# A change to a kernel

A Trainium2 kernel in Tile for eight cores. Each change is traced through the code before it is run; then its result is given, and at the end why.

## The inputs

From the reference program:

~~~python
D_MODEL = 1024
BATCH = 1
SEQ = 512
DEPTH = 2
CHUNK = 64
Q_BLOCK = 128
N_A_LAYERS = DEPTH // 2
N_B_LAYERS = DEPTH - N_A_LAYERS
CONV_WIDTH = 31
D_FF = 4 * D_MODEL
N_HEADS = 8
QK_NOPE_DIM = 128
QK_ROPE_DIM = 64
QK_HEAD_DIM = QK_NOPE_DIM + QK_ROPE_DIM
V_HEAD_DIM = 128
Q_LORA_RANK = 384
KV_LORA_RANK = 256
ROPE_BASE = 10000.0
RMS_EPS = 1e-6
LN_EPS = 1e-5
kernel_name = "yoco_conformer_conv_mla_hybrid"
_drawn_inputs = setup_float32
def setup_float32(seed: int = 0) -> dict:
    key = jax.random.key(0)
    ks = jax.random.split(key, 40)
    f32 = jnp.float32
    def nrm(k, shape, fan_in):
        return jax.random.normal(k, shape, f32) * (fan_in ** -0.5)
    def gain(k, shape):
        return 1.0 + 0.1 * jax.random.normal(k, shape, f32)
    def bias(k, shape):
        return 0.02 * jax.random.normal(k, shape, f32)
    D = D_MODEL
    return {
        "x": jax.random.normal(ks[0], (BATCH, SEQ, D), f32),
        "mix_pre_g": gain(ks[1], (DEPTH, D)),
        "mix_post_g": gain(ks[2], (DEPTH, D)),
        "ffn_pre_g": gain(ks[3], (DEPTH, D)),
        "ffn_post_g": gain(ks[4], (DEPTH, D)),
        "w_ff1": nrm(ks[5], (DEPTH, D, D_FF), D),
        "w_ff2": nrm(ks[6], (DEPTH, D_FF, D), D_FF),
        "conv_w_pw1": nrm(ks[7], (N_A_LAYERS, D, 2 * D), D),
        "conv_b_pw1": bias(ks[8], (N_A_LAYERS, 2 * D)),
        "conv_w_dw": nrm(ks[9], (N_A_LAYERS, CONV_WIDTH, D), CONV_WIDTH),
        "conv_b_dw": bias(ks[10], (N_A_LAYERS, D)),
        "conv_ln_g": gain(ks[11], (N_A_LAYERS, D)),
        "conv_ln_b": bias(ks[12], (N_A_LAYERS, D)),
        "conv_w_pw2": nrm(ks[13], (N_A_LAYERS, D, D), D),
        "conv_b_pw2": bias(ks[14], (N_A_LAYERS, D)),
        "mla_w_dq": nrm(ks[15], (N_B_LAYERS, D, Q_LORA_RANK), D),
        "mla_q_norm_g": gain(ks[16], (N_B_LAYERS, Q_LORA_RANK)),
        "mla_w_uq": nrm(ks[17], (N_B_LAYERS, Q_LORA_RANK, N_HEADS * QK_HEAD_DIM), Q_LORA_RANK),
        "mla_w_o": nrm(ks[18], (N_B_LAYERS, N_HEADS * V_HEAD_DIM, D), N_HEADS * V_HEAD_DIM),
        "kv_in_g": gain(ks[19], (D,)),
        "kv_w_dkv": nrm(ks[20], (D, KV_LORA_RANK), D),
        "kv_norm_g": gain(ks[21], (KV_LORA_RANK,)),
        "kv_w_kr": nrm(ks[22], (D, QK_ROPE_DIM), D),
        "kv_w_uk": nrm(ks[23], (KV_LORA_RANK, N_HEADS * QK_NOPE_DIM), KV_LORA_RANK),
        "kv_w_uv": nrm(ks[24], (KV_LORA_RANK, N_HEADS * V_HEAD_DIM), KV_LORA_RANK),
    }
def setup_float32(seed=0):
    import zlib
    import numpy as np
    out = dict(_drawn_inputs(seed))
    spreads = {}
    factors = {'conv_b_pw1': 2.948, 'conv_ln_b': 2.856, 'mla_q_norm_g': 3.893}
    for name, (base, spread) in spreads.items():
        noise = np.random.default_rng([zlib.crc32(name.encode()), seed]).standard_normal(out[name].shape)
        drawn = base * np.exp(spread * noise) if base else spread * noise
        out[name] = __import__('jax').numpy.asarray(drawn.astype(out[name].dtype))
    for name, factor in factors.items():
        out[name] = (out[name] * factor).astype(out[name].dtype)
    return out
def setup_inputs():
    return {k: jnp.asarray(v).astype(jnp.bfloat16) for k, v in setup_float32(0).items()}
~~~

## The kernel

This version passes the check below. Parts that the changes do not touch are left out, as marked.

~~~python
import numpy as np
import ml_dtypes
from concourse import mybir, bass
from concourse.libnrt import PhysicalAddress, get_dma_mask_from_physical, logical_to_physical_core_id
BF = mybir.dt.bfloat16
F32 = mybir.dt.float32
AF = mybir.ActivationFunctionType
OP = mybir.AluOpType
GRP = [list(range(8))]
ALL8 = ("core_a", "core_b", "hbm")
NARM = 128
RMS_EPS = 1e-6
LN_EPS = 1e-5
def input_shard_spec():
    return {
        "w_ff1": (None, None, "hbm"),
        "w_ff2": (None, "hbm", None),
        "conv_w_dw": (None, None, ALL8),
        "conv_b_dw": (None, ALL8),
        "mla_w_uq": (None, None, "hbm"),
        "mla_w_o": (None, "hbm", None),
        "kv_w_uk": (None, "hbm"),
        "kv_w_uv": (None, "hbm"),
    }
def peers(arm):
    base = arm.logical - arm.logical % 8
    rank = arm.logical % 8
    node = arm.node_id_4
    out = []
    for r in range(8):
        ph = logical_to_physical_core_id(base + r, node, trn_type="TRN2")
        pa = PhysicalAddress.from_phys(ph, node_id=node)
        out.append((r, ph, pa.rid, pa.pnc, get_dma_mask_from_physical(arm.pa.phys, ph)))
    return rank, out
def eight(m):
    bits = [e for e in range(16) if m >> e & 1]
    return sum(1 << e for e in bits[-8:])
C_C, C_S, C_SEL, C_CT, C_ST, C_MR, C_QI = 0, 64, 128, 192, 320, 448, 960
C_PM = 1088
C_W = 1090
def core_tables():
# ... lines 42 to 44 left out
    C = np.concatenate([cos, cos], 1)
    S = np.concatenate([-sin, sin], 1)
# ... lines 47 to 66 left out
def kernel(tc, ins, outs):
    nc = tc.nc
    V, A, G, T = nc.vector, nc.scalar, nc.gpsimd, nc.tensor
# ... lines 70 to 72 left out
    with tc.manual_schedule(), tc.sbuf_pool(name="sb", bufs=1) as pool, tc.sbuf_pool(name="wts", bufs=4) as wp, \
            tc.psum_pool(name="ps", bufs=8) as pp:
        def bank():
            return pp.tile([128, 512], F32, name="bk", tag="bk")
        def tbank():
            return pp.tile([128, 8, 128], BF, name="bk", tag="bk")
        def t8():
            return pool.tile([128, 4096], BF, name="t8", tag="t8", bufs=2)[:]
        def small(name, w=1):
            return pool.tile([128, w], F32, name=name)
        ex_u = pool.tile([128, 8, 128], BF, name="ex_u")
        ex_f = [[pool.tile([128, (768, 256)[h]], BF, name=f"ex_f{l}{h}") for h in range(2)] for l in range(2)]
        ex_o = [pool.tile([128, (768, 256)[h]], BF, name=f"ex_o{h}") for h in range(2)]
        ex_l = pool.tile([128, 3, 8, 64], BF, name="ex_l")
        ex_h = [pool.tile([128, 3, 512], BF, name=f"ex_h{h}") for h in range(2)]
        scr_w = pool.tile([128, 512], BF, name="scr_w")
# ... lines 89 to 91 left out
        def warm(n, w=512, b=None):
            wb = bank() if b is None else b
            for _ in range(n):
                T.matmul(wb[:, 0:w], scr_w[:, 0:128], scr_w[:, 0:w], start=True, stop=True)
        warm(8)
        shared = [ex_u[:], ex_l[:], ex_h[0][:], ex_h[1][:]] + [t[:] for l in ex_f for t in l] + [t[:] for t in ex_o]
        chain, held = [], []
        def after(i, f):
            tc.add_manual_dep(i.ins, f.ins.name,
                              mybir.DependencyInfo(mybir.DependencyClass.Sync, mybir.DependencyReason.DATA), reason="order")
        def hold(f):
            held.append(f)
        def load(dst, src, depth=4):
            i = nc.sync.dma_start(out=dst, in_=src)
            while held:
                after(i, held.pop())
            if len(chain) >= depth:
                tc.add_manual_dep(i.ins, chain[-depth].name,
                                  mybir.DependencyInfo(mybir.DependencyClass.Sync, mybir.DependencyReason.DATA),
                                  reason="queue depth")
            chain.append(i.ins)
        def tiny(dst, src):
            nc.sync.dma_start(out=dst, in_=src)
        ident = pool.tile([128, 128], BF, name="ident")
        xt = t8().rearrange("p (t d) -> p t d", t=4)
        RA_MP = 0
        R_MP, R_FP, R_KV, R_LG, R_LB, R_QN, R_KN = 0, 8, 24, 32, 40, 48, 51
        vecsA = pool.tile([8, 128], BF, name="vecsA")
        vecs1 = pool.tile([3, 128], BF, name="vecs1")
        vecsT = pool.tile([31, 128], BF, name="vecsT")
        vecsB = pool.tile([53, 128], BF, name="vecsB")
        nc.sync.dma_start(out=xt[:, 0, :], in_=x[0, 0:128, :])
        A.dma_start(out=vecsA[:], in_=ins["mix_pre_g"][0].rearrange("(k c) -> k c", c=128))
        A.dma_start(out=ident[:], in_=ident_d[:, :])
        A.dma_start(out=vecsT[:], in_=ins["conv_w_dw"][0])
# ... lines 127 to 130 left out
        G.dma_start(out=vecs1[0:2, :],
                    in_=ins["conv_b_pw1"][0].rearrange("(s c) -> s c", s=2)[:, bass.ds(gpid * 128, 128)])
        wpw1 = pool.tile([128, 2048], BF, name="t4", tag="t4", bufs=1)[:].rearrange("p (k c) -> p k c", k=8)
# ... lines 134 to 136 left out
        tab = pool.tile([128, C_W], BF, name="tab")
        x_own = pool.tile([128, 1024], BF, name="x_own")
        bpw2 = pool.tile([1, 1024], BF, name="bpw2")
        wpw2 = [wp.tile([128, 4, 1024], BF, name="w2", tag="w2") for _ in range(2)]
# ... lines 141 to 147 left out
        gbr = pool.tile([128, 1024], BF, name="gbr")
# ... lines 149 to 155 left out
        def load_gb(name, src):
            gb[name] = pool.tile([128, 1024], BF, name="gb", tag="gb", bufs=2)
            load(gb[name][:], src.partition_broadcast(128))
        load_gb("mpost0", ins["mix_post_g"][0])
        w1c, w2c = [[], []], [[], []]
        def load_w1(l, c, k0=0, k1=8):
            if k0 == 0:
                w1c[l].append(wp.tile([128, 8, 512], BF, name="w1", tag="w1"))
            w = w1c[l][c]
            src = ins["w_ff1"][l, :, c * 512:(c + 1) * 512].rearrange("(k p) c -> p k c", p=128)
            for k in range(k0, k1, 2):
                load(w[:, k:k + 2, :], src[:, k:k + 2, :])
        def load_w2(l, c, k0=0, k1=4):
            if k0 == 0:
                w2c[l].append(wp.tile([128, 4, 1024], BF, name="w2", tag="w2"))
            src = ins["w_ff2"][l, c * 512:(c + 1) * 512, :].rearrange("(k p) c -> p k c", p=128)
            for k in range(k0, k1):
                load(w2c[l][c][:, k, :], src[:, k, :])
        load_w1(0, 0)
        with tc.collective(replica_groups=GRP, shared_outs=shared, sems=10) as cc:
            def pair_send(sends):
                for arm in tc.SwitchCoreId([mybir.EngineType.Pool], n=NARM):
                    rank, ps = peers(arm)
                    r, ph, rid, pnc, m = ps[rank ^ 1]
                    for dst, src, sem in sends:
                        cc.remote_dma(dst[:], src[:], remote_sem=sem, pid=pnc, routing_id=rid, dma_engine_mask=m)
                for dst, src, sem in sends:
                    cc.wait_inc(sem, 16, acquire=[dst[:]])
            tsw = small("tsw", 2)
            V.memset(tsw[:], 1.0)
            def act_set(f):
                A.activation(tsw[:, 0:1], tsw[:, 1:2], f)
            mh = small("mh")
            V.memset(mh[:], -0.5)
            ones = pool.tile([128, 128], BF, name="ones")
            V.memset(ones[:], 1.0)
            onesD = pool.tile([128, 128], BF, name="onesD")
            V.memset(onesD[:, 0:64], 1.0 / 1024)
            V.memset(onesD[:, 64:128], -1.0 / 1024)
            up = pool.tile([128, 544], BF, name="up")
            V.memset(up[:, 0:32], 0.0)
            scr = pool.tile([128, 1024], BF, name="scr")
            scr2 = pool.tile([128, 1024], BF, name="scr2")
            def rsq(dst, src, scale, eps, w=1):
                tmp = pool.tile([128, w], F32, name="rsqt", tag="rsqt", bufs=4)
                V.tensor_scalar(tmp[:], src, scale, eps, OP.mult, OP.add)
                G.tensor_tensor(dst, tmp[:], mh[:], OP.pow)
            ident32 = pool.tile([128, 32], BF, name="ident32")
# ... lines 204 to 211 left out
            tapb = pool.tile([128, 31], BF, name="tapb")
            diag = pool.tile([128, 31, 32], BF, name="diag")
# ... lines 214 to 217 left out
            us = pool.tile([128, 8, 128], BF, name="us")
            crs = [pool.tile([128, 512], BF, name=f"crs{r}") for r in range(4)]
            xb = {}
            def xtrans(t):
                bs = xb[t] = [tbank()] if t < 3 else [tbank(), tbank()]
                for k in (range(8) if t < 3 else (4, 5, 6, 7, 0, 1, 2, 3)):
                    T.transpose(bs[k // 4 % len(bs)][:, k, :], xt[:, t, k * 128:(k + 1) * 128], ident[:])
            def gain_evac(t, k0, k1, b):
                V.tensor_tensor(xT[:, k0:k1, t * 128:(t + 1) * 128], b[:, k0:k1, :],
                                vA[:, RA_MP + k0:RA_MP + k1].unsqueeze(2).broadcast_to([128, k1 - k0, 128]), OP.mult)
            def xsq(t):
                A.activation(scr[:], xt[:, t, :], AF.Square, accum_out=ssq[:, t:t + 1])
            def xrs(t):
                rsq(rs[:, t:t + 1], ssq[:, t:t + 1], 1.0 / 1024, RMS_EPS)
            rdg = pool.tile([128, 4, 128], BF, name="rdg")
            def rdiag(t):
                V.tensor_scalar(rdg[:, t, :], ident[:], rs[:, t:t + 1], None, OP.mult)
            Rb = pool.tile([128, 512], F32, name="Rb")
            def rrow(hf):
                b = bank()
                for t in (2 * hf, 2 * hf + 1):
                    T.matmul(b[:, (t % 2) * 128:(t % 2 + 1) * 128], ones[:], rdg[:, t, :], start=True, stop=True)
                A.activation(Rb[:, hf * 256:hf * 256 + 256], b[:, 0:256], AF.Copy)
            pb1 = {}
            def pw1(hf, s):
                b = pb1[hf, s] = bank()
                for k in range(8):
                    T.matmul(b[:, 0:256], wpw1[:, k, s * 128:(s + 1) * 128], xT[:, k, hf * 256:hf * 256 + 256],
                             start=(k == 0), stop=(k == 7))
            ths = {}
            def glu_gate(hf):
                th = ths[hf] = pool.tile([128, 256], F32, name="th", tag="th", bufs=2)
                V.tensor_tensor(th[:], pb1[hf, 1][:, 0:256], Rb[:, hf * 256:hf * 256 + 256], OP.mult)
            def glu_sig(hf):
                A.activation(ths[hf][:], ths[hf][:], AF.Tanh, bias=bgH[:], scale=0.5)
                A.activation(ths[hf][:], ths[hf][:], AF.Copy, bias=0.5, scale=0.5)
            ats = {}
            def glu_out(hf, step):
                if step == 0:
                    ats[hf] = pool.tile([128, 256], F32, name="at", tag="at", bufs=2)
                    V.tensor_tensor(ats[hf][:], pb1[hf, 0][:, 0:256], Rb[:, hf * 256:hf * 256 + 256], OP.mult)
                else:
                    V.scalar_tensor_tensor(up[:, 30 + hf * 256:286 + hf * 256], ats[hf][:], v1[:, 0:1], ths[hf][:],
                                           OP.add, OP.mult)
            cr = []
            def conv():
                cr.extend(bank() for _ in range(4))
                for q in range(8):
                    for c in range(4):
                        j = q * 4 + c
                        if j > 30:
                            continue
                        for r in range(4):
                            T.matmul(cr[r][32 * c:32 * c + 32, :], diag[32 * r:32 * r + 32, j, :],
                                     up[32 * r:32 * r + 32, j:j + 512], start=(q == 0), stop=(j + 4 > 30),
                                     skip_group_check=True, tile_position=(32 * r, 32 * c))
            def conv_evac():
                for r in range(4):
                    if r % 2 == 0:
                        V.tensor_copy(crs[r][:], cr[r][:])
                    else:
                        A.activation(crs[r][:], cr[r][:], AF.Copy)
# ... lines 280 to 350 left out
            dgg = pool.tile([128, 8, 128], BF, name="dgg")
# ... lines 352 to 362 left out
            qrT = [pool.tile([128, 2, 128], BF, name=f"qrT{i}") for i in range(2)]
            latr = [pool.tile([128, 512], BF, name=f"latr{i}") for i in range(2)]
# ... lines 365 to 371 left out
            mr2 = pool.tile([128, 2], BF, name="mr2")
            mrow = pool.tile([128, 128], BF, name="mrow")
# ... lines 374 to 378 left out
            warm(6)
            cc.wait_inc(cc.sems[0], 16, acquire=[ex_u[:]])
            ub = ex_u
            sq = pool.tile([128, 8, 128], BF, name="sq")
# ... lines 383 to 395 left out
            dgl = pool.tile([128, 128], BF, name="dg", tag="dg", bufs=2)
# ... lines 397 to 403 left out
            rln = pool.tile([128, 128], BF, name="rln")
            V.tensor_copy(rln[:], rl_p[:, 0:128])
            warm(2)
            yn = pool.tile([128, 8, 128], BF, name="yn")
            sl = pool.tile([128, 8, 128], BF, name="sl")
            tn = pool.tile([128, 8, 128], BF, name="tn")
# ... lines 410 to 431 left out
            wdq = pool.tile([128, 8, 384], BF, name="wdq")
            wuq = pool.tile([128, 3, 768], BF, name="wuq")
            wuv = pool.tile([128, 2, 512], BF, name="wuv")
            tw = t8()
            wkv = tw[:, 0:2560].rearrange("p (k c) -> p k c", k=8)
            wuk = tw[:, 2560:3584].rearrange("p (k c) -> p k c", k=2)
            load_w2(0, 2)
            load(wkv[:, :, 0:256], ins["kv_w_dkv"][:, :].rearrange("(k p) c -> p k c", p=128))
            load(wkv[:, :, 256:320], ins["kv_w_kr"][:, :].rearrange("(k p) c -> p k c", p=128))
            load_w2(0, 3)
            dsrc = ins["mla_w_dq"][0].rearrange("(k p) c -> p k c", p=128)
            for k in (4, 6, 0, 2):
                load(wdq[:, k:k + 2], dsrc[:, k:k + 2])
            usrc = ins["mla_w_uq"][0].rearrange("(k p) c -> p k c", p=128)
            load(wuk[:], ins["kv_w_uk"][:, :].rearrange("(k p) c -> p k c", p=128))
            load_gb("fpost0", ins["ffn_post_g"][0])
            wo = t8().rearrange("p (k c) -> p k c", k=4)
            osrc = ins["mla_w_o"][0].rearrange("(k p) c -> p k c", p=128)
            wq4 = wuq[:].rearrange("p k (h c) -> p k h c", h=4)
            uqr = pool.tile([128, 3, 4, 64], BF, name="uqr")
            uqs = pool.tile([128, 3, 4, 64], BF, name="uqs")
            ukT = pool.tile([128, 4, 256], BF, name="ukT")
            class Post:
                def __init__(self, name, m, h_in, g, e2):
                    self.name, self.m, self.h_in, self.g, self.e2 = name, m, h_in, g, e2
                    self.st = small(name + "s", 8)
                    self.mg = pool.tile([128, 1024], BF, name="mg", tag="mg", bufs=2)
                    self.hT = None
                def square(self, i):
                    b, c0, w = self.m[i]
                    A.activation(scr[:, c0:c0 + w], b, AF.Square, accum_out=self.st[:, i:i + 1])
                def gain(self, i):
                    b, c0, w = self.m[i]
                    V.tensor_tensor(self.mg[:, c0:c0 + w], b, gb[self.g][:, c0:c0 + w], OP.mult)
                def acc(self, i):
                    st = self.st
                    V.tensor_scalar(st[:, 4 + i:5 + i], st[:, i:i + 1], 1.0 / 1024, self.e2 if i == 0 else st[:, 3 + i:4 + i],
                                    OP.mult, OP.add)
                def early(self):
                    self.square(0)
                    self.gain(1)
                    self.square(1)
                    self.acc(0)
                    self.gain(0)
                    self.acc(1)
                def last(self):
                    i, st = len(self.m) - 1, self.st
                    self.square(i)
                    A.activation(st[:, 3:4], st[:, i:i + 1], AF.Sqrt, bias=st[:, 3 + i:4 + i], scale=1.0 / 1024)
                    self.gain(i)
                    V.reciprocal(st[:, 7:8], st[:, 3:4])
                def base(self):
                    self.hT = [bank(), bank()]
                    for k in range(8):
                        T.matmul(self.hT[k // 4][:, (k % 4) * 128:(k % 4 + 1) * 128], self.h_in[:, k * 128:(k + 1) * 128], ident[:],
                                 start=(k % 4 == 0), stop=False, skip_group_check=True)
                def trans(self):
                    dg = pool.tile([128, 128], BF, name="dg", tag="dg", bufs=2)
                    V.tensor_scalar(dg[:], ident[:], self.st[:, 7:8], None, OP.mult)
                    for k in (4, 5, 6, 7, 0, 1, 2, 3):
                        T.matmul(self.hT[k // 4][:, (k % 4) * 128:(k % 4 + 1) * 128], self.mg[:, k * 128:(k + 1) * 128], dg[:],
                                 start=False, stop=True, skip_group_check=True)
                def evac(self, name, row, engs):
                    hT = pool.tile([128, 8, 128], BF, name="hT", tag="hT", bufs=2)
                    if row is not None:
                        def vg(k0, k1):
                            q = self.hT[k0 // 4][:].rearrange("p (k c) -> p k c", k=4)
                            V.tensor_tensor(hT[:, k0:k1, :], q[:, k0 % 4:k0 % 4 + k1 - k0, :],
                                            vT[:, row + k0:row + k1].unsqueeze(2).broadcast_to([128, k1 - k0, 128]), OP.mult)
                        def ag(k):
                            A.activation(hT[:, k, :], self.hT[k // 4][:, (k % 4) * 128:(k % 4 + 1) * 128], AF.Copy,
                                         scale=vT[:, row + k:row + k + 1])
                        ag(4)
                        vg(6, 8)
                        ag(5)
                        vg(0, 3)
                        ag(3)
                        return hT
                    for i in range(2):
                        o_ = hT[:, i * 4:i * 4 + 4, :].rearrange("p k c -> p (k c)")
                        if engs[i] == "V":
                            V.tensor_copy(o_, self.hT[i][:])
                        else:
                            A.activation(o_, self.hT[i][:], AF.Copy)
                    return hT
                def new_h(self, hs=(0, 1)):
                    if 0 in hs:
                        self.h = pool.tile([128, 1024], BF, name="hn", tag="hn", bufs=3)
                    hn = self.h
                    for h in hs:
                        ss = slice(h * 512, h * 512 + 512)
                        V.scalar_tensor_tensor(hn[:, ss], self.mg[:, ss], self.st[:, 7:8], self.h_in[:, ss], OP.mult, OP.add)
                    return hn
                def base_last(self):
                    self.hb = bank()
                    T.matmul(self.hb[:], ident[:], self.h_in[:, 512:1024], start=True, stop=False, skip_group_check=True)
                def new_h_last(self):
                    hn = pool.tile([128, 1024], BF, name="hn", tag="hn", bufs=3)
                    dg = pool.tile([128, 128], BF, name="dg", tag="dg", bufs=2)
                    V.tensor_scalar(dg[:], ident[:], self.st[:, 7:8], None, OP.mult)
                    T.matmul(self.hb[:], dg[:], self.mg[:, 512:1024], start=False, stop=True, skip_group_check=True)
                    V.scalar_tensor_tensor(hn[:, 0:512], self.mg[:, 0:512], self.st[:, 7:8], self.h_in[:, 0:512], OP.mult, OP.add)
                    A.activation(hn[:, 512:1024], self.hb[:], AF.Copy)
                    return hn
                def stat(self, name):
                    st = small(name, 3)
                    for h in range(2):
                        A.activation(scr[:, h * 512:h * 512 + 512], self.h[:, h * 512:h * 512 + 512], AF.Square,
                                     accum_out=st[:, (0, 2)[h]:(1, 3)[h]])
                    V.tensor_scalar(st[:, 1:2], st[:, 0:1], 1.0 / 1024, RMS_EPS, OP.mult, OP.add)
                    V.tensor_scalar(st[:, 1:2], st[:, 2:3], 1.0 / 1024, st[:, 1:2], OP.mult, OP.add)
                    return st
            def evac_out(ps, engs):
                sb = pool.tile([128, sum(w for _, w in ps)], BF, name=f"sb{len(ps)}", tag=f"sb{len(ps)}", bufs=2)
                o = 0
                for (b, w), e in zip(ps, engs):
                    if e == "V":
                        f = V.tensor_copy(sb[:, o:o + w], b)
                    else:
                        f = A.activation(sb[:, o:o + w], b, AF.Copy)
                    o += w
                return sb, f
            def pair_add(ps, ex):
                o = 0
                for b, w in ps:
                    T.matmul(b, ident[:], ex[:, o:o + w], start=False, stop=True, skip_group_check=True)
                    o += w
            def out_banks():
                bs = [bank(), bank(), bank()]
                pa = [(bs[0][:], 512), (bs[1][:, 0:256], 256)]
                pb = [(bs[2][:, 0:256], 256)]
                return pa, pb, [(bs[0][:], 0, 512), (bs[1][:, 0:256], 512, 256), (bs[2][:, 0:256], 768, 256)]
            def ffn(l, P0, hT, sems):
# ... lines 565 to 568 left out
                r = pool.tile([128, 16, 128], BF, name="r", tag="r")
                for c in range(4):
                    b = bank()
                    KF = (4, 6, 7, 5, 0, 1, 2, 3)
# ... lines 573 to 576 left out
                    for k, jj in seq:
                        T.matmul(b[:, jj * 128:(jj + 1) * 128], w1c[l][c][:, k, jj * 128:(jj + 1) * 128], hT[:, k, :],
                                 start=(k == 4 and (c > 0 or jj == 0)), stop=(k == 3), skip_group_check=(c == 0))
                    rr = pool.tile([128, 512], F32, name="rr", tag="rr", bufs=2)
                    A.activation(rr[:], b[:], AF.Relu)
                    V.tensor_tensor(r[:, c * 4:c * 4 + 4, :].rearrange("p k c -> p (k c)"), rr[:], rr[:], OP.mult)
                pa, pb, pieces = out_banks()
                P1 = Post(f"pf{l}", pieces, h, f"fpost{l}", e2[:])
                for j in range(16):
                    T.matmul(pa[0][0], r[:, j, :], w2c[l][j // 4][:, j % 4, 0:512], start=(j == 0), stop=(j == 15))
                    T.matmul(pa[1][0], r[:, j, :], w2c[l][j // 4][:, j % 4, 512:768], start=(j == 0), stop=(j == 15))
                if l == 0:
                    for k in range(8):
                        V.tensor_scalar(wkv[:, k, :], wkv[:, k, :], vT[:, R_KV + k:R_KV + k + 1], None, OP.mult)
                    for k in (4, 5, 6, 7, 0, 1, 2, 3):
                        (V if k >= 4 else G).tensor_scalar(wdq[:, k, :], wdq[:, k, :], vT[:, R_MP + k:R_MP + k + 1], None, OP.mult)
                sa, _ = evac_out(pa, "VA")
                if l == 0:
                    for k in range(2):
                        V.tensor_scalar(wuk[:, k, :], wuk[:, k, :], vT[:, R_KN + k:R_KN + k + 1], None, OP.mult)
                for j in range(16):
                    T.matmul(pb[0][0], r[:, j, :], w2c[l][j // 4][:, j % 4, 768:1024], start=(j == 0), stop=(j == 15))
                sb, f = evac_out(pb, "A")
                pair_send([(ex_f[l][0], sa, cc.sems[sems]), (ex_f[l][1], sb, cc.sems[sems + 1])])
                if l == 0:
                    hold(f)
                    for k in range(3):
                        load(wuq[:, k], usrc[:, k])
                    load(wuv[:], ins["kv_w_uv"][:, :].rearrange("(k p) c -> p k c", p=128))
                    for k in range(4):
                        load(wo[:, k], osrc[:, k])
                pair_add(pa, ex_f[l][0])
                if l == 0:
                    P1.base()
                else:
                    P1.base_last()
                P1.early()
                if l == 0:
                    for k in range(3):
# ... lines 616 to 618 left out
                pair_add(pb, ex_f[l][1])
                P1.last()
                if l == 0:
                    tb = tbank()
# ... lines 623 to 637 left out
            warm(1)
            hT = P0.evac("hT0", R_FP, "VA")
            P1 = ffn(0, P0, hT, 1)
            P1.trans()
            warm(2)
            hkv = hq = P1.evac("hkv", None, "VA")
            KO = (4, 5, 6, 7, 0, 1, 2, 3)
            kv, kvr, cq, lt, qn, qr = (bank() for _ in range(6))
            ql = [bank(), bank()]
            hsq = sq
            A.activation(hsq[:, 4:7], hkv[:, 4:7], AF.Square)
            V.tensor_tensor(hsq[:, 0:4], hkv[:, 0:4], hkv[:, 0:4], OP.mult)
            V.tensor_tensor(hsq[:, 7], hkv[:, 7], hkv[:, 7], OP.mult)
            for k in KO:
                T.matmul(kv[:, 0:256], hkv[:, k, :], wkv[:, k, 0:256], start=(k == 4), stop=(k == 3))
            for k in KO:
                T.matmul(kvr[:, 64:65], hsq[:, k, :], onesD[:, 0:1], start=(k == 4), stop=(k == 3), skip_group_check=True)
            for k in KO:
                T.matmul(kvr[:, 0:64], hkv[:, k, :], wkv[:, k, 256:320], start=(k == 4), stop=(k == 3))
            cqp = [cq[:, 0:128], cq[:, 128:256], ql[1][:, 0:128]]
            def cq_mm(j):
                for k in range(8):
                    T.matmul(cqp[j], wdq[:, k, j * 128:(j + 1) * 128], hq[:, k, :], start=(k == 0), stop=(k == 7))
# ... lines 661 to 664 left out
            ckv = pool.tile([128, 384], BF, name="ckv")
# ... lines 666 to 676 left out
            sel2 = pool.tile([128, 2, 64], BF, name="sel2")
# ... lines 678 to 687 left out
            cqT = pool.tile([128, 3, 128], BF, name="cqT")
            cqs = pool.tile([128, 3, 128], BF, name="cqs")
            for j in range(3):
                V.tensor_scalar(cqT[:, j, :], cqp[j], vT[:, R_QN + j:R_QN + j + 1], None, OP.mult)
            lsrc = pool.tile([128, 3, 64], BF, name="lsrc")
            hold(A.activation(lsrc[:].rearrange("p k c -> p (k c)"), lt[:, 0:192], AF.Copy))
            cc.remote_dma_broadcast_einops(ex_l[:], lsrc[:], remote_sem=cc.sems[3], repeat="R p k f -> S p k R f")
            load_gb("mpost1", ins["mix_post_g"][1])
            load_w1(1, 0)
            load_w1(1, 1)
            load_w1(1, 2)
            load_w1(1, 3, 0, 4)
            A.activation(cqs[:, 0:2].rearrange("p k c -> p (k c)"), cq[:, 0:256], AF.Square)
            A.activation(cqs[:, 2], cqp[2], AF.Square)
            for k in range(2):
                V.tensor_scalar(wuv[:, k, :], wuv[:, k, :], vT[:, R_KN + k:R_KN + k + 1], None, OP.mult)
            h1 = P1.new_h((0,))
            for hh in range(4):
# ... lines 706 to 714 left out
            qnT = pool.tile([128, 4, 128], BF, name="qnT")
# ... lines 716 to 718 left out
            G.tensor_tensor(qs[:, 1:2], qs[:, 1:2], mh[:], OP.pow)
            P1.new_h((1,))
            cc.wait_inc(cc.sems[3], 16, acquire=[ex_l[:]])
            for i in range(2):
                sl_ = slice(i * 64, i * 64 + 64)
                G.tensor_copy(latr[i][sl_, :], ex_l[sl_, 2].rearrange("p r c -> p (r c)"))
            qlT = pool.tile([128, 4, 2, 128], BF, name="qlT")
            for g2 in range(2):
# ... lines 727 to 730 left out
            qrt = pool.tile([128, 2, 2, 128], BF, name="qrt")
# ... lines 732 to 742 left out
            P = pv[:, 0:2048].rearrange("p (h c) -> p h c", h=4)
            PT = pv[:, 2048:4096].rearrange("p (h t c) -> p h t c", h=4, t=4)
            vv = pool.tile([128, 2048], BF, name="t4", tag="t4", bufs=1)[:].rearrange("p (k c) -> p k c", k=4)
            oT = pool.tile([128, 4, 128], BF, name="oT")
            vps = {}
            def score(hh):
                b = sc[hh]
                for k in range(2):
                    T.matmul(b[:], qlT[:, hh, k, :], lat[:, k, :], start=(k == 0), stop=False)
                T.matmul(b[:], qrT[hh % 2][:, hh // 2, :], latr[hh % 2][:], start=False, stop=True)
            def smax(hh):
                b = sc[hh]
                V.tensor_reduce(nmx[:, hh:hh + 1], b[:], mybir.AxisListType.X, OP.max)
                V.tensor_scalar(nmx[:, 4 + hh:5 + hh], nmx[:, hh:hh + 1], qs[:, 3:4], None, OP.mult)
                A.activation(P[:, hh, :], b[:], AF.Exp, bias=nmx[:, 4 + hh:5 + hh], scale=qs[:, 2:3], accum_out=nmx[:, 8 + hh:9 + hh])
            def vproj(t):
                b = vps[t] = bank()
                for k in range(2):
                    T.matmul(b[:], lat[:, k, t * 128:(t + 1) * 128], wuv[:, k, :], start=(k == 0), stop=(k == 1))
            def vevac(t):
                A.activation(vv[:, t, :], vps[t][:], AF.Copy)
            dgs = {}
            def recip(a, b):
                V.reciprocal(nmx[:, 12 + a:12 + b], nmx[:, 8 + a:8 + b])
            def pdiag(hh):
                dg = dgs[hh] = pool.tile([128, 128], BF, name="dgp", tag="dgp", bufs=4)
                V.tensor_scalar(dg[:], ident[:], nmx[:, 12 + hh:13 + hh], None, OP.mult)
            pts, ob = {}, {}
            def ptmm(hh):
                b = pts[hh] = bank()
                for t in range(4):
                    T.matmul(b[:, t * 128:(t + 1) * 128], P[:, hh, t * 128:(t + 1) * 128], dgs[hh][:], start=True, stop=True)
            def ptev(hh, eng):
                o_ = PT[:, hh].rearrange("p t c -> p (t c)")
                if eng == "V":
                    V.tensor_copy(o_, pts[hh][:])
                else:
                    A.activation(o_, pts[hh][:], AF.Copy)
            def pvmm(hh):
                ob[hh] = bank()
                for t in range(4):
                    T.matmul(ob[hh][:, 0:128], vv[:, t, hh * 128:(hh + 1) * 128], PT[:, hh, t, :],
                             start=(t == 0), stop=(t == 3))
            def pvev(hh, eng):
                src = ob[hh][:, 0:128]
                if eng == "V":
                    V.tensor_copy(oT[:, hh], src)
                else:
                    A.activation(oT[:, hh], src, AF.Copy)
# ... lines 792 to 801 left out
            smax(3)
            vproj(2)
            recip(0, 3)
            for hh in range(3):
                pdiag(hh)
                ptmm(hh)
            vproj(3)
# ... lines 809 to 824 left out
            pa, pb, pieces = out_banks()
            P2 = Post("p2", pieces, h1, "mpost1", RMS_EPS)
            for hh in range(4):
                T.matmul(pa[0][0], oT[:, hh, :], wo[:, hh, 0:512], start=(hh == 0), stop=(hh == 3))
                T.matmul(pa[1][0], oT[:, hh, :], wo[:, hh, 512:768], start=(hh == 0), stop=(hh == 3))
            sa, _ = evac_out(pa, "VA")
            for hh in range(4):
                T.matmul(pb[0][0], oT[:, hh, :], wo[:, hh, 768:1024], start=(hh == 0), stop=(hh == 3))
            sb, f = evac_out(pb, "A")
            act_set(AF.Sqrt)
            pair_send([(ex_o[0], sa, cc.sems[4]), (ex_o[1], sb, cc.sems[5])])
            hold(f)
            load_w1(1, 3, 4, 8)
            for c in range(3):
                load_w2(1, c)
            load_gb("fpost1", ins["ffn_post_g"][1])
            load_w2(1, 3)
            P2.base()
            warm(2)
            pair_add(pa, ex_o[0])
            P2.early()
            pair_add(pb, ex_o[1])
            P2.last()
            warm(5)
            P2.trans()
            warm(1)
            hT = P2.evac("hT1", R_FP + 8, "VA")
            P3 = ffn(1, P2, hT, 6)
            h3 = P3.new_h_last()
            fsem = (cc.sems[8], cc.sems[9])
            flags = small("flags", 4)
            for arm in tc.SwitchCoreId([mybir.EngineType.Pool], n=NARM):
                rank, ps = peers(arm)
                if rank >= 2:
                    r, ph, rid, pnc, mk = ps[0]
# ... lines 860 to 867 left out
            for h in range(2):
                for arm in tc.SwitchCoreId([mybir.EngineType.Pool], n=NARM):
                    if arm.logical % 8 == 0:
                        cc.wait_inc(fsem[h], 48, acquire=[ex_h[h][:]])
                fl.append(G.memset(flags[:, 1 + h:2 + h], 0.0))
        for h in range(2):
# ... lines 874 to 876 left out
~~~

## The check

Each version is built for the chip and then run in the instruction-level simulator with its race detector on. The run must end, and the outputs must be finite and agree with the reference within bounds. A version can fail by a data race, a semaphore race, a deadlock, NaN or inf, wrong values, a read of memory that it has not written, or a refusal by the build. The simulator fills memory that was never written with NaN and refuses most reads of bytes that still belong to an earlier tile. Tile gives a tile its slot at its first write; tiles of one tag take their slots in the order in which the code first writes them, while other ready work may be reordered; a deadlock over slots is found when the kernel is built. The race detector takes semaphore waits and drains, with what follows from them, as order. Queue order serves between TensorE's matmuls and transposes, except in the row-tile case below; on another engine it does not order a compute instruction's write after an earlier compute instruction's read, whatever the distance. It also counts as data races, when nothing orders them, two engines on one PSUM bank and 32-partition quadrant, reads included; two matmuls from different row tiles of one tiling mode into one bank and quadrant; and two Pool instructions in which different Q7 cores both read or both write the same 16 partitions, the cores being counted from each operand's start partition. A wait on an engine's compute instruction covers its earlier compute instructions. Most reads of SBUF or PSUM bytes last written under another tensor's name are refused, padding included.

## Change 1, to the kernel above

~~~diff
--- before.py
+++ after.py
@@ -81,8 +81,9 @@
         def small(name, w=1):
             return pool.tile([128, w], F32, name=name)
         ex_u = pool.tile([128, 8, 128], BF, name="ex_u")
-        ex_f = [[pool.tile([128, (768, 256)[h]], BF, name=f"ex_f{l}{h}") for h in range(2)] for l in range(2)]
-        ex_o = [pool.tile([128, (768, 256)[h]], BF, name=f"ex_o{h}") for h in range(2)]
+        PW = (512, 384, 128)
+        ex_f = [[pool.tile([128, w], BF, name=f"ex_f{l}{h}") for h, w in enumerate(PW)] for l in range(2)]
+        ex_o = [pool.tile([128, w], BF, name=f"ex_o{h}") for h, w in enumerate(PW)]
         ex_l = pool.tile([128, 3, 8, 64], BF, name="ex_l")
         ex_h = [pool.tile([128, 3, 512], BF, name=f"ex_h{h}") for h in range(2)]
         scr_w = pool.tile([128, 512], BF, name="scr_w")
@@ -172,7 +173,7 @@
             for k in range(k0, k1):
                 load(w2c[l][c][:, k, :], src[:, k, :])
         load_w1(0, 0)
-        with tc.collective(replica_groups=GRP, shared_outs=shared, sems=10) as cc:
+        with tc.collective(replica_groups=GRP, shared_outs=shared, sems=13) as cc:
             def pair_send(sends):
                 for arm in tc.SwitchCoreId([mybir.EngineType.Pool], n=NARM):
                     rank, ps = peers(arm)
@@ -436,15 +437,12 @@
             wkv = tw[:, 0:2560].rearrange("p (k c) -> p k c", k=8)
             wuk = tw[:, 2560:3584].rearrange("p (k c) -> p k c", k=2)
             load_w2(0, 2)
+            load_w2(0, 3)
+            load(wuk[:], ins["kv_w_uk"][:, :].rearrange("(k p) c -> p k c", p=128))
             load(wkv[:, :, 0:256], ins["kv_w_dkv"][:, :].rearrange("(k p) c -> p k c", p=128))
             load(wkv[:, :, 256:320], ins["kv_w_kr"][:, :].rearrange("(k p) c -> p k c", p=128))
-            load_w2(0, 3)
             dsrc = ins["mla_w_dq"][0].rearrange("(k p) c -> p k c", p=128)
-            for k in (4, 6, 0, 2):
-                load(wdq[:, k:k + 2], dsrc[:, k:k + 2])
             usrc = ins["mla_w_uq"][0].rearrange("(k p) c -> p k c", p=128)
-            load(wuk[:], ins["kv_w_uk"][:, :].rearrange("(k p) c -> p k c", p=128))
-            load_gb("fpost0", ins["ffn_post_g"][0])
             wo = t8().rearrange("p (k c) -> p k c", k=4)
             osrc = ins["mla_w_o"][0].rearrange("(k p) c -> p k c", p=128)
             wq4 = wuq[:].rearrange("p k (h c) -> p k h c", h=4)
@@ -467,13 +465,10 @@
                     st = self.st
                     V.tensor_scalar(st[:, 4 + i:5 + i], st[:, i:i + 1], 1.0 / 1024, self.e2 if i == 0 else st[:, 3 + i:4 + i],
                                     OP.mult, OP.add)
-                def early(self):
-                    self.square(0)
-                    self.gain(1)
-                    self.square(1)
-                    self.acc(0)
-                    self.gain(0)
-                    self.acc(1)
+                def step(self, i):
+                    self.square(i)
+                    self.gain(i)
+                    self.acc(i)
                 def last(self):
                     i, st = len(self.m) - 1, self.st
                     self.square(i)
@@ -541,26 +536,19 @@
                     V.tensor_scalar(st[:, 1:2], st[:, 0:1], 1.0 / 1024, RMS_EPS, OP.mult, OP.add)
                     V.tensor_scalar(st[:, 1:2], st[:, 2:3], 1.0 / 1024, st[:, 1:2], OP.mult, OP.add)
                     return st
-            def evac_out(ps, engs):
-                sb = pool.tile([128, sum(w for _, w in ps)], BF, name=f"sb{len(ps)}", tag=f"sb{len(ps)}", bufs=2)
-                o = 0
-                for (b, w), e in zip(ps, engs):
-                    if e == "V":
-                        f = V.tensor_copy(sb[:, o:o + w], b)
-                    else:
-                        f = A.activation(sb[:, o:o + w], b, AF.Copy)
-                    o += w
+            def evac_out(b, e):
+                w = b.shape[-1]
+                sb = pool.tile([128, w], BF, name=f"sb{w}", tag=f"sb{w}", bufs=2)
+                if e == "V":
+                    f = V.tensor_copy(sb[:], b)
+                else:
+                    f = A.activation(sb[:], b, AF.Copy)
                 return sb, f
-            def pair_add(ps, ex):
-                o = 0
-                for b, w in ps:
-                    T.matmul(b, ident[:], ex[:, o:o + w], start=False, stop=True, skip_group_check=True)
-                    o += w
+            def pair_add(b, ex):
+                T.matmul(b, ident[:], ex[:], start=False, stop=True, skip_group_check=True)
             def out_banks():
-                bs = [bank(), bank(), bank()]
-                pa = [(bs[0][:], 512), (bs[1][:, 0:256], 256)]
-                pb = [(bs[2][:, 0:256], 256)]
-                return pa, pb, [(bs[0][:], 0, 512), (bs[1][:, 0:256], 512, 256), (bs[2][:, 0:256], 768, 256)]
+                pbs = [bank()[:, 0:w] for w in PW]
+                return pbs, [(p, c0, w) for p, c0, w in zip(pbs, (0, 512, 896), PW)]
             def ffn(l, P0, hT, sems):
                 h = P0.new_h()
                 st = P0.stat(f"fst{l}")
@@ -580,43 +568,51 @@
                     rr = pool.tile([128, 512], F32, name="rr", tag="rr", bufs=2)
                     A.activation(rr[:], b[:], AF.Relu)
                     V.tensor_tensor(r[:, c * 4:c * 4 + 4, :].rearrange("p k c -> p (k c)"), rr[:], rr[:], OP.mult)
-                pa, pb, pieces = out_banks()
+                pbs, pieces = out_banks()
                 P1 = Post(f"pf{l}", pieces, h, f"fpost{l}", e2[:])
-                for j in range(16):
-                    T.matmul(pa[0][0], r[:, j, :], w2c[l][j // 4][:, j % 4, 0:512], start=(j == 0), stop=(j == 15))
-                    T.matmul(pa[1][0], r[:, j, :], w2c[l][j // 4][:, j % 4, 512:768], start=(j == 0), stop=(j == 15))
-                if l == 0:
-                    for k in range(8):
-                        V.tensor_scalar(wkv[:, k, :], wkv[:, k, :], vT[:, R_KV + k:R_KV + k + 1], None, OP.mult)
-                    for k in (4, 5, 6, 7, 0, 1, 2, 3):
-                        (V if k >= 4 else G).tensor_scalar(wdq[:, k, :], wdq[:, k, :], vT[:, R_MP + k:R_MP + k + 1], None, OP.mult)
-                sa, _ = evac_out(pa, "VA")
+                def ff2(i):
+                    c0 = pieces[i][1]
+                    for j in range(16):
+                        T.matmul(pbs[i], r[:, j, :], w2c[l][j // 4][:, j % 4, c0:c0 + PW[i]], start=(j == 0), stop=(j == 15))
+                ff2(0)
                 if l == 0:
                     for k in range(2):
                         V.tensor_scalar(wuk[:, k, :], wuk[:, k, :], vT[:, R_KN + k:R_KN + k + 1], None, OP.mult)
-                for j in range(16):
-                    T.matmul(pb[0][0], r[:, j, :], w2c[l][j // 4][:, j % 4, 768:1024], start=(j == 0), stop=(j == 15))
-                sb, f = evac_out(pb, "A")
-                pair_send([(ex_f[l][0], sa, cc.sems[sems]), (ex_f[l][1], sb, cc.sems[sems + 1])])
+                s0, f0 = evac_out(pbs[0], "V")
+                ff2(1)
                 if l == 0:
-                    hold(f)
-                    for k in range(3):
-                        load(wuq[:, k], usrc[:, k])
-                    load(wuv[:], ins["kv_w_uv"][:, :].rearrange("(k p) c -> p k c", p=128))
-                    for k in range(4):
-                        load(wo[:, k], osrc[:, k])
-                pair_add(pa, ex_f[l][0])
+                    hold(f0)
+                    load_gb("fpost0", ins["ffn_post_g"][0])
+                    for k in (4, 6):
+                        load(wdq[:, k:k + 2], dsrc[:, k:k + 2])
+                    for k in range(8):
+                        V.tensor_scalar(wkv[:, k, :], wkv[:, k, :], vT[:, R_KV + k:R_KV + k + 1], None, OP.mult)
+                s1, f1 = evac_out(pbs[1], "V")
+                ff2(2)
+                s2, f2 = evac_out(pbs[2], "A")
+                pair_send([(e_, s_, cc.sems[sems + i]) for i, (e_, s_) in enumerate(zip(ex_f[l], (s0, s1, s2)))])
+                pair_add(pbs[0], ex_f[l][0])
                 if l == 0:
                     P1.base()
                 else:
                     P1.base_last()
-                P1.early()
+                P1.step(0)
                 if l == 0:
+                    hold(f2)
+                    for k in (0, 2):
+                        load(wdq[:, k:k + 2], dsrc[:, k:k + 2])
+                    for k in range(3):
+                        load(wuq[:, k], usrc[:, k])
+                    load(wuv[:], ins["kv_w_uv"][:, :].rearrange("(k p) c -> p k c", p=128))
+                    for k in range(2):
+                        load(wo[:, k], osrc[:, k])
                     for k in range(3):
                         G.tensor_copy(uqs[:, k, :, 0:32], wq4[:, k, :, 160:192])
                         G.tensor_copy(uqs[:, k, :, 32:64], wq4[:, k, :, 128:160])
                         G.tensor_copy(uqr[:, k], wq4[:, k, :, 128:192])
-                pair_add(pb, ex_f[l][1])
+                pair_add(pbs[1], ex_f[l][1])
+                P1.step(1)
+                pair_add(pbs[2], ex_f[l][2])
                 P1.last()
                 if l == 0:
                     tb = tbank()
@@ -640,6 +636,10 @@
             P1 = ffn(0, P0, hT, 1)
             P1.trans()
             warm(2)
+            def dqfold(ks_):
+                for k in ks_:
+                    V.tensor_scalar(wdq[:, k, :], wdq[:, k, :], vT[:, R_MP + k:R_MP + k + 1], None, OP.mult)
+            dqfold(range(4, 8))
             hkv = hq = P1.evac("hkv", None, "VA")
             KO = (4, 5, 6, 7, 0, 1, 2, 3)
             kv, kvr, cq, lt, qn, qr = (bank() for _ in range(6))
@@ -648,6 +648,7 @@
             A.activation(hsq[:, 4:7], hkv[:, 4:7], AF.Square)
             V.tensor_tensor(hsq[:, 0:4], hkv[:, 0:4], hkv[:, 0:4], OP.mult)
             V.tensor_tensor(hsq[:, 7], hkv[:, 7], hkv[:, 7], OP.mult)
+            dqfold(range(4))
             for k in KO:
                 T.matmul(kv[:, 0:256], hkv[:, k, :], wkv[:, k, 0:256], start=(k == 4), stop=(k == 3))
             for k in KO:
@@ -656,8 +657,8 @@
                 T.matmul(kvr[:, 0:64], hkv[:, k, :], wkv[:, k, 256:320], start=(k == 4), stop=(k == 3))
             cqp = [cq[:, 0:128], cq[:, 128:256], ql[1][:, 0:128]]
             def cq_mm(j):
-                for k in range(8):
-                    T.matmul(cqp[j], wdq[:, k, j * 128:(j + 1) * 128], hq[:, k, :], start=(k == 0), stop=(k == 7))
+                for k in KO:
+                    T.matmul(cqp[j], wdq[:, k, j * 128:(j + 1) * 128], hq[:, k, :], start=(k == 4), stop=(k == 3))
             cq_mm(0)
             cq_mm(1)
             ks = small("ks", 8)
@@ -691,12 +692,12 @@
                 V.tensor_scalar(cqT[:, j, :], cqp[j], vT[:, R_QN + j:R_QN + j + 1], None, OP.mult)
             lsrc = pool.tile([128, 3, 64], BF, name="lsrc")
             hold(A.activation(lsrc[:].rearrange("p k c -> p (k c)"), lt[:, 0:192], AF.Copy))
-            cc.remote_dma_broadcast_einops(ex_l[:], lsrc[:], remote_sem=cc.sems[3], repeat="R p k f -> S p k R f")
+            cc.remote_dma_broadcast_einops(ex_l[:], lsrc[:], remote_sem=cc.sems[4], repeat="R p k f -> S p k R f")
+            for k in range(2, 4):
+                load(wo[:, k], osrc[:, k])
             load_gb("mpost1", ins["mix_post_g"][1])
-            load_w1(1, 0)
-            load_w1(1, 1)
-            load_w1(1, 2)
-            load_w1(1, 3, 0, 4)
+            for c in range(3):
+                load_w1(1, c)
             A.activation(cqs[:, 0:2].rearrange("p k c -> p (k c)"), cq[:, 0:256], AF.Square)
             A.activation(cqs[:, 2], cqp[2], AF.Square)
             for k in range(2):
@@ -718,7 +719,7 @@
             V.tensor_scalar(qs[:, 1:2], lt[:, 256:257], 1.0 / 384, ks[:, 3:4], OP.mult, OP.add)
             G.tensor_tensor(qs[:, 1:2], qs[:, 1:2], mh[:], OP.pow)
             P1.new_h((1,))
-            cc.wait_inc(cc.sems[3], 16, acquire=[ex_l[:]])
+            cc.wait_inc(cc.sems[4], 16, acquire=[ex_l[:]])
             for i in range(2):
                 sl_ = slice(i * 64, i * 64 + 64)
                 G.tensor_copy(latr[i][sl_, :], ex_l[sl_, 2].rearrange("p r c -> p (r c)"))
@@ -801,11 +802,11 @@
             smax(2)
             smax(3)
             vproj(2)
+            vproj(3)
             recip(0, 3)
             for hh in range(3):
                 pdiag(hh)
                 ptmm(hh)
-            vproj(3)
             for t in range(1, 4):
                 vevac(t)
             recip(3, 4)
@@ -822,36 +823,40 @@
             pvev(1, "A")
             pvev(2, "V")
             pvev(3, "A")
-            pa, pb, pieces = out_banks()
+            act_set(AF.Sqrt)
+            pbs, pieces = out_banks()
             P2 = Post("p2", pieces, h1, "mpost1", RMS_EPS)
-            for hh in range(4):
-                T.matmul(pa[0][0], oT[:, hh, :], wo[:, hh, 0:512], start=(hh == 0), stop=(hh == 3))
-                T.matmul(pa[1][0], oT[:, hh, :], wo[:, hh, 512:768], start=(hh == 0), stop=(hh == 3))
-            sa, _ = evac_out(pa, "VA")
-            for hh in range(4):
-                T.matmul(pb[0][0], oT[:, hh, :], wo[:, hh, 768:1024], start=(hh == 0), stop=(hh == 3))
-            sb, f = evac_out(pb, "A")
-            act_set(AF.Sqrt)
-            pair_send([(ex_o[0], sa, cc.sems[4]), (ex_o[1], sb, cc.sems[5])])
+            so = []
+            for i in range(3):
+                c0 = pieces[i][1]
+                for hh in range(4):
+                    T.matmul(pbs[i], oT[:, hh, :], wo[:, hh, c0:c0 + PW[i]], start=(hh == 0), stop=(hh == 3))
+                s_, f = evac_out(pbs[i], "VAV"[i])
+                so.append(s_)
+                if i == 0:
+                    hold(f)
+            pair_send([(e_, s_, cc.sems[5 + i]) for i, (e_, s_) in enumerate(zip(ex_o, so))])
             hold(f)
-            load_w1(1, 3, 4, 8)
+            load_w1(1, 3)
             for c in range(3):
                 load_w2(1, c)
             load_gb("fpost1", ins["ffn_post_g"][1])
             load_w2(1, 3)
             P2.base()
             warm(2)
-            pair_add(pa, ex_o[0])
-            P2.early()
-            pair_add(pb, ex_o[1])
+            pair_add(pbs[0], ex_o[0])
+            P2.step(0)
+            pair_add(pbs[1], ex_o[1])
+            P2.step(1)
+            pair_add(pbs[2], ex_o[2])
             P2.last()
             warm(5)
             P2.trans()
             warm(1)
             hT = P2.evac("hT1", R_FP + 8, "VA")
-            P3 = ffn(1, P2, hT, 6)
+            P3 = ffn(1, P2, hT, 8)
             h3 = P3.new_h_last()
-            fsem = (cc.sems[8], cc.sems[9])
+            fsem = (cc.sems[11], cc.sems[12])
             flags = small("flags", 4)
             for arm in tc.SwitchCoreId([mybir.EngineType.Pool], n=NARM):
                 rank, ps = peers(arm)
~~~

### Trace

**Step 1, inventory by hunk.**
- `ex_f` and `ex_o` become three tiles each, widths `PW = (512, 384, 128)`; `shared` flattens them.
- `sems=13` replaces 10.
- Early loads: `load_w2(0, 3)` and `wuk` go before `wkv`; the `wdq` and `fpost0` loads leave.
- `Post.early` becomes `step(i)`: square, gain, acc.
- `evac_out` and `pair_add` work on one piece, and `out_banks` gives one bank per piece; tags are `sb512`, `sb384`, `sb128`.
- `ffn`: `ff2(i)` three times; the `wuk` fold moves earlier; `wkv` fold moves; `wdq` fold leaves; three sends; loads split by `hold(f0)` and `hold(f2)`.
- `dqfold` on VectorE after `P1.trans`; `cq_mm` runs in `KO` order.
- Latent broadcast uses `sems[4]`; `wo` rows 2 and 3 and `load_w1(1, 3)` move later.
- `vproj(3)` precedes `recip`; `act_set(AF.Sqrt)` precedes the output projection; that projection has three pieces.
- `ffn(1, …, 8)`, `fsem` is 11 and 12.

**Step 2, shapes of the exchange.** The column starts are `(0, 512, 896)`, and 512 + 384 + 128 = 1024, so the pieces cover 0–511, 512–895 and 896–1023 with no gap. `bank()[:, 0:w]` gives [128,512], [128,384], [128,128]. `w = b.shape[-1]` gives the same widths, so `sb` is [128,w], and `zip(ex_f[l], (s0, s1, s2))` pairs 512 with 512, 384 with 384 and 128 with 128. `pair_add` multiplies `ident` by `ex[:]`, [128,w], into the [128,w] PSUM slice. Each fits one 2 KiB bank. SBUF use does not grow: 768 + 256 columns become 512 + 384 + 128.

**Step 3, semaphores.** Is any index used twice? `sems[0]` is awaited for `ex_u`. `ffn(0, P0, hT, 1)` uses 1, 2, 3. The broadcast and its wait both use 4. `cc.sems[5 + i]` uses 5, 6, 7. `ffn(1, P2, hT, 8)` uses 8, 9, 10. `fsem` uses 11 and 12. That is 13 distinct indices, 0 to 12, matching `sems=13`. In each `pair_send` every core sends one piece per semaphore to `rank ^ 1` and receives one, and `wait_inc(sem, 16)` matches the full 16 of that one DMA here. The wait on `sems[4]` and its sender moved together. No index is shared.

**Step 4, accumulation in PSUM.** For i = 0, `ff2` issues j = 0 with `start=True`, j = 7 with neither flag, j = 15 with `stop=True`; i = 1 and 2 do the same in other banks. `pair_add` then has `start=False`. Could a start clear a live partial sum? Each piece has its own `bank()`, so the clear over its bank touches no other piece. The bits stay set after the last matmul, so `pair_add` adds. In `cq_mm`, `KO` begins with 4 and ends with 3, and `start=(k == 4), stop=(k == 3)` fits. `cq_mm(1)` clears bits in the bank of `cqp[0]`, but that group is complete and clearing bits leaves data. These sums are right.

**Step 5, statistics in `step`.** `acc(0)` writes st[4] = st[0]/1024 + e2. `acc(1)` writes st[5] = st[1]/1024 + st[4]. `last` has i = 2: bias is `st[:, 3 + i:4 + i]` = st[5], and st[3] = sqrt(st[2]/1024 + st[5]). Every column is written before its read. `square(i)` on ScalarE and `gain(i)` on VectorE now name one bank back to back; do they collide? Tile tracks accesses per bank and serializes a pair of engines there, so `gain(i)` waits for `square(i)`. `pair_add(pbs[1])` writes another bank, and its earlier reader, the evacuation `f1`, is ordered likewise. `scr` is written by ScalarE only and not read. No unordered pair.

**Step 6, gains.** `gb["fpost0"]` is now filled inside `ffn` after `Post` is built. `Post` stores only the key, and `gain` looks it up at `P1.step(0)`, after `load_gb` in the code. Slots of `gb` with bufs=2: mpost0 slot 0, fpost0 slot 1, mpost1 slot 0 after P0's gains, fpost1 slot 1 after P1's gains. First writes keep that order.

**Step 7, the sync queue and a cycle.** Loads issue in order: w2(0,2), w2(0,3), wuk, wkv, kr, then fpost0 gated on `f0`, wdq 4 and 6, then wdq 0 gated on `f2`, wdq 2, wuq, wuv, wo 0 and 1. VectorE before `f0` needs `wuk`, loaded ahead of the gate, and ff2(0), whose `w2c[0][3]` is also ahead of the gate. After `f0` come the `wkv` folds, also ahead of it; then `f1`. ScalarE's `f2` needs ff2(2) only. So `f2` never waits on a load behind itself. `held` is emptied by the next load, `fpost0` for `f0` and wdq 0 for `f2`. The depth dependency points four loads back, always earlier. No cycle closes.

**Step 8, `wdq`, `wuq` and `wo`.** `wdq` rows 4–7 come from k = 4, 6 and rows 0–3 from k = 0, 2; `dqfold(range(4, 8))` and `dqfold(range(4))` scale each row exactly once, traced after its load and before `cq_mm`. `wuq` loads are traced before `G.tensor_copy(uqs…)`. The removed Pool folds leave no reader behind. `wuk` is folded once, and `wkv` once per k. `wo` is a `t8` tile: of the printed ones, `xt`, `tw`, `wo` in first-write order; rows 0 and 1 start it in `ffn`, rows 2 and 3 follow after the `lsrc` gate, and the projection reads all four later. `tw` is first written by `wuk` rather than `wkv`, the same tile.

**Step 9, weight slots.** `w1` has four slots; layer 1 chunks 0, 1, 2 load after layer 0's first FFN matmuls, and `load_w1(1, 3)` with k0 = 0 appends index 3, rows 0–7. It is gated by two held evacuations, both of instructions before it (`f` at i = 0 on VectorE and i = 2 on VectorE). Neither depends on w1. `w2` keeps its order 0, 1, 2, 3.

**Step 10, bank slots in attention.** With `vproj(3)` early, four `sc` and up to four `vps` can fill all eight slots. Does `ptmm(0)` then stall for ever? It needs `dgs[0]`, after `recip(0, 3)`, which needs the exponentials of 0, 1, 2. Those are the last reads of sc[0..2] in `smax`, none waiting on later TensorE work. Three slots free for three `ptmm`. The next comes from sc[3] after `smax(3)`, and `vevac` frees the rest. `vproj(3)` itself precedes no evacuation that it depends on except possibly bank frees from earlier readers. Parts of this region are left out, but the printed order has no backward dependency.

**Step 11, smaller places.** `act_set(AF.Sqrt)` earlier than the Copy evacuations is harmless: the ScalarE page says copy appears in every table set, and the Exp uses are behind it. PSUM banks around P2: three pieces, two for `hT`, one for `warm`, six of eight. `sb512` has three uses on two slots; the third, in ffn(1), follows the first exchange, whose slot release Tile ties to its accessors, the remote DMA included. Part of `ffn` and the code building P0 is left out; whether an unseen line calls `early` cannot be told, and a three-piece `early` would not suit another piece count.

**Step 12, weighing.** No fault was found. The riskiest new access is `step`'s same-bank reads by two engines, closed by Tile's per-bank serialization; next are the gated loads, closed by `wuk`, `wkv` and `w2` being queued ahead of `hold(f0)`. The forecast is that it passes.

Verdict before the run: it passes the check (chance of passing: 86 in 100).

### Result

The version passed the check.

## Why change 1 passed

A near version read memory that it had not written, or went out of bounds:

~~~text
concourse.bass_interp.WorkerFailure: Worker process crashed during simulation: 1 (exit code 1), 2 (exit code 1), 3 (exit code 1), 4 (exit code 1), 5 (exit code 1), 6 (exit code 1), 7 (exit code 1), 8 (exit code 1)
Worker 1 raised RuntimeError: Attempt to read data for sbuf tensor ex_f00_106 (id: 7) accessed memory that's uninitialized
(The other workers' errors are in this exception's `raised`, and on stderr.)
~~~

From that version to this one:

~~~diff
--- before.py
+++ after.py
@@ -590,4 +590,6 @@
                 s1, f1 = evac_out(pbs[1], "V")
                 ff2(2)
+                s2, f2 = evac_out(pbs[2], "A")
+                pair_send([(e_, s_, cc.sems[sems + i]) for i, (e_, s_) in enumerate(zip(ex_f[l], (s0, s1, s2)))])
                 pair_add(pbs[0], ex_f[l][0])
                 if l == 0:
@@ -595,7 +597,5 @@
                 else:
                     P1.base_last()
-                s2, f2 = evac_out(pbs[2], "A")
                 P1.step(0)
-                pair_send([(e_, s_, cc.sems[sems + i]) for i, (e_, s_) in enumerate(zip(ex_f[l], (s0, s1, s2)))])
                 if l == 0:
                     hold(f2)
~~~

The place most easily broken is the first `pair_add` in `ffn`, which reads the peer's piece from `ex_f[l][0]`. `pair_send` ends with `cc.wait_inc(sem, 16, acquire=[dst[:]])`. By the settled rule for eight cores, that call only declares the coming count and holds no engine; reads and writes of `dst` traced later on this core wait for it, those traced earlier do not.

In this version `s2, f2 = evac_out(pbs[2], "A")` and `pair_send(...)` stand before `pair_add(pbs[0], ex_f[l][0])`, so the TensorE read of `ex_f[l][0]` waits for 16. The output projection keeps the same order: `pair_send` with `ex_o`, then `pair_add(pbs[0], ex_o[0])`.

The near version traced `pair_add(pbs[0], ex_f[l][0])` first and `pair_send` only after `P1.step(0)`. Nothing gated that read. All eight workers crashed; worker 1 reports a read of `ex_f00_106` that is uninitialized. That tensor is the l = 0, h = 0 piece. The message does not name the instruction; the only reader of that tile in the printed code is this `pair_add`.

Moving the two lines up is the only difference between the versions, so it accounts for the change. How either order behaves on a chip: not run.

The trace in hindsight. Step 12 rested the forecast on step 5's per-bank serialization and step 7's load order. Step 3 checked that `wait_inc(sem, 16)` matches one DMA, but no step set the trace order of `pair_send` against `pair_add`, on which the near version fails; step 12 ranked other accesses as riskiest. Step 10 (`sc`, part of the attention order) and step 8 (other `t8` users) rested partly on left-out lines, as did step 5's claim that `scr` is not read. Step 11 left open an unseen call of `early`. The pass settles for the simulator that no slot deadlock, stale slot or missing method was met.

To carry over. When a change splits or moves an exchange, check for each receive buffer that the `wait_inc` naming it in `acquire=` is traced before the first read of that buffer; a matching count alone does not gate an earlier read.
